# A change to a kernel

A Trainium2 kernel in raw Bass for eight cores. Each change is traced through the code before it is run; then its result is given, and at the end why.

## The inputs

From the reference program:

~~~python
D_MODEL = 1024
BATCH = 8
SEQ = 4096
DEPTH = 1
GRID_W = 64
CTX_LEN = 256
FOURIER_WIDTH = D_MODEL // 2
FOURIER_GROUPS = 4
FOURIER_GROUP_DIM = FOURIER_WIDTH // FOURIER_GROUPS
LRU_WIDTH = D_MODEL
LRU_HEADS = 8
LRU_HEAD_DIM = LRU_WIDTH // LRU_HEADS
LRU_CONV_W = 4
LRU_C = 8.0
N_DIR = 2
D_FF = 2816
N_MOD = 6
RMS_EPS = 1e-6
IN_WIDTH = FOURIER_WIDTH + 2 * LRU_WIDTH + 2 * D_MODEL
def setup_inputs(seed: int = 0) -> dict:
    key = jax.random.key(seed)
    ks = jax.random.split(key, 24)
    f32 = jnp.float32
    L, D, R, F = DEPTH, D_MODEL, LRU_WIDTH, FOURIER_WIDTH
    def nrm(k, shape, scale):
        return jax.random.normal(k, shape, f32) * scale
    a_target = jax.random.uniform(ks[12], (L, N_DIR, R), f32, 0.9, 0.999)
    sig = a_target ** (1.0 / LRU_C)
    lru_lambda = jnp.log(sig) - jnp.log1p(-sig)
    return {
        "x": nrm(ks[0], (BATCH, SEQ, D), 1.0),
        "c": nrm(ks[1], (BATCH, D), 1.0),
        "ctx": nrm(ks[2], (BATCH, CTX_LEN, D), 1.0),
        "c_ctx": nrm(ks[3], (D,), 1.0),
        "mod_w": nrm(ks[4], (L, D, N_MOD * D), 0.5 * D ** -0.5),
        "mod_b": nrm(ks[5], (L, N_MOD * D), 0.02),
        "norm1_g": 1.0 + nrm(ks[6], (L, D), 0.02),
        "norm2_g": 1.0 + nrm(ks[7], (L, D), 0.02),
        "w_in": nrm(ks[8], (L, D, IN_WIDTH), D ** -0.5),
        "lru_conv_w": nrm(ks[9], (L, LRU_CONV_W, R), LRU_CONV_W ** -0.5),
        "lru_conv_b": nrm(ks[10], (L, R), 0.02),
        "lru_ga_w": nrm(ks[11], (L, N_DIR, LRU_HEADS, LRU_HEAD_DIM, LRU_HEAD_DIM), LRU_HEAD_DIM ** -0.5),
        "lru_ga_b": nrm(ks[13], (L, N_DIR, R), 0.02),
        "lru_gx_w": nrm(ks[14], (L, N_DIR, LRU_HEADS, LRU_HEAD_DIM, LRU_HEAD_DIM), LRU_HEAD_DIM ** -0.5),
        "lru_gx_b": nrm(ks[15], (L, N_DIR, R), 0.02),
        "lru_lambda": lru_lambda,
        "w_fourier": nrm(ks[16], (L, F, D), F ** -0.5),
        "w_lru_out": nrm(ks[17], (L, R, D), R ** -0.5),
        "w_o": nrm(ks[18], (L, D, D), D ** -0.5),
        "ffn_w_up": nrm(ks[19], (L, D, 2 * D_FF), D ** -0.5),
        "ffn_conv_w": nrm(ks[20], (L, 3, 3, 2 * D_FF), 1.0 / 3.0),
        "ffn_conv_b": nrm(ks[21], (L, 2 * D_FF), 0.02),
        "ffn_w_down": nrm(ks[22], (L, D_FF, D), D_FF ** -0.5),
        "final_g": 1.0 + nrm(ks[23], (D,), 0.02),
    }
~~~

## The kernel

This version passes the check below. Parts that the changes do not touch are left out, as marked.

~~~python
import itertools
import numpy as np
import ml_dtypes
import concourse.bass as bass
import concourse.mybir as mybir
from concourse.bass_utils import run_bass_kernel_spmd
AF = mybir.ActivationFunctionType
ALU = mybir.AluOpType
F32 = mybir.dt.float32
BF16 = mybir.dt.bfloat16
SB_BASE = 16640
SB_END = 229344
NTOK = 4096
D = 1024
NCTX = 256
DFF = 2816
EPS = 1e-6
YSCALE = float(1.0 / np.sqrt(4096.0 * 128.0))
NB = 8
class Q:
    def __init__(self, e, passed):
        self.e = e
        self.passed = passed
    def wait_ge(self, sem, v):
        if v > 0 and self.passed.get(sem, 0) < v:
            self.passed[sem] = v
            self.e.wait_ge(SEM[sem], v + BASE.get(sem, 0))
SEM = {}
BASE = {}
COUNT = {}
def inc(name, n=1):
    COUNT[name] += n
    return SEM[name], n
def build_program():
    nc = bass.Bass("TRN2", target_bir_lowering=False)
    def din(name, shape, dt=F32):
        return nc.dram_tensor(name, list(shape), dt, kind="ExternalInput").ap()
# ... lines 38 to 66 left out
    out_d = nc.dram_tensor("out", [NTOK, D], F32, kind="ExternalOutput").ap()
    win_s = nc.dram_tensor("win_s", [18, 128, 2048], BF16, kind="Internal").ap()
    wf_s = nc.dram_tensor("wf_s", [4, 128, 1024], BF16, kind="Internal").ap()
    wr_s = nc.dram_tensor("wr_s", [4, 128, 2048], BF16, kind="Internal").ap()
    wo_s = nc.dram_tensor("wo_s", [4, 128, 2048], BF16, kind="Internal").ap()
    wu_s = nc.dram_tensor("wu_s", [22, 128, 2048], BF16, kind="Internal").ap()
    wd_s = nc.dram_tensor("wd_s", [2, 128, 22, 512], BF16, kind="Internal").ap()
    zf_s = nc.dram_tensor("zf_s", [NTOK, 512], BF16, kind="Internal").ap()
    y_s = nc.dram_tensor("y_s", [8, 128, 4, 512], BF16, kind="Internal").ap()
    gate_s = nc.dram_tensor("gate_s", [8, 8, 128, 2, 512], F32, kind="Internal").ap()
    r_s = nc.dram_tensor("r_s", [8, 128, 4096], BF16, kind="Internal").ap()
    h2_s = nc.dram_tensor("h2_s", [128, 8, 2112], BF16, kind="Internal").ap()
    z1_s = nc.dram_tensor("z1_s", [32, 128, 512], BF16, kind="Internal").ap()
    x1_s = nc.dram_tensor("x1_s", [NTOK, D], F32, kind="Internal").ap()
    ps = [nc.alloc_psum_tensor(f"ps{i}", [128, 512], F32) for i in range(8)]
    class Alloc:
        def __init__(self, off):
            self.off = off
        def __call__(self, name, shape, dtype):
            n = 2 if dtype == BF16 else 4
            for d in shape[1:]:
                n *= d
            off, self.off = self.off, self.off + (n + 63) // 64 * 64
            assert self.off <= SB_END, (name, self.off)
            return nc.alloc_sbuf_tensor_at(name, list(shape), dtype, offset=off)
# ... lines 92 to 102 left out
    lcw = sb("lcw", [128, 8, 4], F32)
    lcb = sb("lcb", [128, 8], F32)
    gab = sb("gab", [128, 2, 8], F32)
    gxb = sb("gxb", [128, 2, 8], F32)
# ... lines 107 to 109 left out
    FBQ = sb("FBQ", [128, 44, 4], F32)
    I32 = sb("I32", [128, 32], BF16)
    small = sb("small", [128, 64], F32)
    SEL = sb("SEL", [2, 128], F32)
    EPS_AP = sb("EPS_AP", [128, 1], F32)
    QUARTER = sb("QUARTER", [128, 1], F32)
    G2ROW = sb("G2ROW", [128, D], F32)
    FGROW = sb("FGROW", [128, D], F32)
# ... lines 118 to 120 left out
    GA = sb("GA", [128, 2048], BF16)
    GX = sb("GX", [128, 2048], BF16)
    DYN = (sb.off + 63) // 64 * 64
    HB = [Alloc(DYN + 8192 * i)(f"HB{i}", [128, 8, 512], BF16) for i in range(NB)]
    R_OFF = DYN + 65536
    al = Alloc(R_OFF)
    ZXH = al("ZXH", [128, 4100], BF16)
    late_off = al.off
    WLX = al("WLX", [128, 8, 128], BF16)
    WLY = al("WLY", [128, 8, 128], BF16)
    WLF = [al(f"WLF{i}", [128, 8, 128], BF16) for i in range(2)]
    WLR = [al(f"WLR{i}", [128, 8, 128], BF16) for i in range(2)]
    lru_off = al.off
    LU = al("LU", [128, 4096], F32)
    LUB = al("LUB", [128, 4096], BF16)
    LSET = [(al(f"LR{i}", [128, 1024], F32), al(f"LI{i}", [128, 1024], F32), al(f"LA{i}", [128, 1024], F32)) for i in range(2)]
    LDG = al("LDG", [128, 2, 4, 128], BF16)
    LCAR = al("LCAR", [128, 16], F32)
    GTL = al("GTL", [128, 4096], BF16)
    GR = [al(f"GR{i}", [128, 512], F32) for i in range(4)]
    y_off = al.off
    LH1 = al("LH1", [128, 4096], F32)
    LHB = al("LHB", [128, 1024], F32)
    LSET.append((al("LR2", [128, 1024], F32), al("LI2", [128, 1024], F32), al("LA2", [128, 1024], F32)))
    Y = Alloc(y_off)("Y", [128, 4, 4096], BF16)
# ... lines 146 to 149 left out
    def need(names, soft=False):
        for n in names.split():
            handle, total = free.pop() if free and not soft else (nc.alloc_semaphore(name=n), 0)
            SEM[n], BASE[n], COUNT[n] = handle, total, total
    def over(names):
        for n in names.split():
            free.append((SEM[n], COUNT[n]))
# ... lines 157 to 164 left out
                def _(e):
                    pe(Q(e, passed["pe"]))
            if act:
                @block.scalar
                def _(e):
                    act(Q(e, passed["act"]))
            if dve:
                @block.vector
                def _(e):
                    dve(Q(e, passed["dve"]))
            if pool:
                @block.gpsimd
                def _(e):
                    pool(Q(e, passed["pool"]))
            if sp:
                @block.sync
                def _(e):
                    sp(Q(e, passed["sp"]))
    def act_norm_stats(q, i, xt, junk):
        e, sc = q.e, small[:, (2 * i) % 64:(2 * i) % 64 + 2]
        e.activation(out=junk[:], in_=xt, func=AF.Square, accum_out=sc[:, 0:1]).then_inc(*inc("n_sum"))
        q.wait_ge("n_sum", i + 1)
        e.activation(out=sc[:, 1:2], in_=sc[:, 0:1], func=AF.Sqrt, bias=EPS_AP[:, 0:1], scale=1.0 / D).then_inc(*inc("n_rms"))
    def dve_norm_scale(q, i, xt, xs):
        e, sc = q.e, small[:, (2 * i) % 64:(2 * i) % 64 + 2]
        q.wait_ge("n_rms", i + 1)
        e.reciprocal(out=sc[:, 1:2], in_=sc[:, 1:2]).then_inc(*inc("n_rcp"))
        q.wait_ge("n_rcp", i + 1)
        q.wait_ge("n_tr", 2 * (i - 1))
        e.tensor_scalar(out=xs[i % 2][:], in0=xt, scalar1=sc[:, 1:2], scalar2=None, op0=ALU.mult).then_inc(*inc("n_xs"))
    def pe_norm_transpose(q, i, xs, banks, evicted):
        e = q.e
        q.wait_ge("n_xs", i + 1)
        for half in range(2):
            q.wait_ge("n_eva" if half == 0 else "n_evd", evicted)
            for c in range(4):
                kc = half * 4 + c
                ins = e.transpose(ps[banks[half]][:, c * 128:(c + 1) * 128], xs[i % 2][:, kc * 128:(kc + 1) * 128], identf[:])
            ins.then_inc(*inc("n_tr"))
    def act_norm_evict(q, i, scol, bcol, dst, bank):
        q.wait_ge("n_tr", 2 * i + 1)
        for kc in range(4):
            ins = q.e.activation(out=dst(kc), in_=ps[bank][:, kc * 128:(kc + 1) * 128], func=AF.Identity,
                                 bias=bcol[:, kc:kc + 1], scale=scol[:, kc:kc + 1])
        ins.then_inc(*inc("n_eva"))
    def dve_norm_evict(q, i, scol, bcol, dst, bank):
        q.wait_ge("n_tr", 2 * i + 2)
        for kc in range(4, 8):
            ins = q.e.tensor_scalar(out=dst(kc), in0=ps[bank][:, (kc - 4) * 128:(kc - 3) * 128], scalar1=scol[:, kc:kc + 1],
                                    scalar2=bcol[:, kc:kc + 1], op0=ALU.mult, op1=ALU.add)
        ins.then_inc(*inc("n_evd"))
    need("modin silu rowmm rowcp modmm mrow modtr modcp sel fgt lamt")
    al = Alloc(DYN)
    MW = al("MW", [128, 8, 6144], BF16)
    MROW = al("MROW", [2, 6144], F32)
    MBROW = al("MBROW", [2, 6144], F32)
    CV = al("CV", [128, 8, 2], F32)
    SCB = al("SCB", [128, 8, 2], BF16)
    FGT = al("FGT", [2, D], F32)
# ... lines 224 to 226 left out
    def sp_mod(q):
        e = q.e
        e.dma_start(out=CV[:], in_=cvec_d).then_inc(*inc("modin", 16))
        e.dma_start(out=MBROW[:], in_=modb_d).then_inc(*inc("modin", 16))
        for dst, src in ((identf, idf_d), (identb, idb_d), (cc, cc_d), (n1g, n1g_d), (n2g, n2g_d), (lcw, lcw_d), (lcb, lcb_d),
                         (gab, gab_d), (gxb, gxb_d), (cneg, lam_d), (I32, i32_d), (FBQ, fbq_d)):
            e.dma_start(out=dst[:], in_=src).then_inc(*inc("consts", 16))
        q.wait_ge("sel", 3)
        e.dma_start(out=FGT[0:1, :], in_=fg_d).then_inc(*inc("fgt", 16))
    def convert_win(e, m):
        k = 0 if m < 6 else 1 + (m - 6) // 4
        e.dma_start(out=win_s[m].rearrange("p (kc c) -> p kc c", c=256), in_=win_v[m]).then_inc(*inc(f"cv_win{k}", 16))
    def pool_mod(q):
        e = q.e
        for i in range(6):
            e.dma_start(out=MW[:, :, i * 1024:(i + 1) * 1024], in_=modw_v[:, :, i * 1024:(i + 1) * 1024]).then_inc(*inc(f"mw{i}", 16))
        e.dma_start(out=GA[:], in_=ga_d).then_inc(*inc("gates", 16))
        e.dma_start(out=GX[:], in_=gx_d).then_inc(*inc("gates", 16))
        for m in range(6):
            convert_win(e, m)
    def act_mod(q):
        e = q.e
        q.wait_ge("modin", 32)
        e.activation(out=SCB[:], in_=CV[:], func=AF.Silu).then_inc(*inc("silu"))
        for r, row in enumerate((G1ROW, G2ROW, FGROW)):
            for hc in range(2):
                q.wait_ge("rowmm", 2 * r + hc + 1)
                e.activation(out=row[:, hc * 512:(hc + 1) * 512], in_=ps[3 + hc][:], func=AF.Copy, scale=0.5 if r == 0 else 1.0).then_inc(*inc("rowcp"))
        q.wait_ge("consts", 192)
        e.activation(out=cneg[:], in_=cneg[:], func=AF.Exp, scale=-1.0).then_inc(*inc("lamt"))
        q.wait_ge("lamt", 1)
        e.activation(out=cneg[:], in_=cneg[:], func=AF.Ln, bias=1.0).then_inc(*inc("lamt"))
    def pe_mod(q):
        e = q.e
# ... lines 261 to 310 left out
    WA = al("WA", [128, 6, 8, 256], BF16)
    XA = [al(f"XA{i}", [128, 4, D], F32) for i in range(2)]
    JUNK = al("JUNK", [128, D], BF16)
    XS = [al(f"XS{i}", [128, D], F32) for i in range(2)]
    ZFO = [al(f"ZFO{i}", [128, 4, 512], BF16) for i in range(3)]
# ... lines 316 to 322 left out
    HLC = al("HLC", [128, 8, 256], BF16)
    ZXC = al("ZXC", [128, 8, 260], BF16)
    assert al.off <= R_OFF
    x_v = x_d.rearrange("(b j p) d -> b p j d", p=128, j=4)
    def ctx_dst(j):
        return lambda kc: HLC[:, kc, j * 128:(j + 1) * 128]
    def gate_slot(h):
        return h // 2, 4 + h // 2, slice((h % 2) * 256, (h % 2) * 256 + 256)
    def sp_ctx(q):
        e = q.e
        e.dma_start(out=XA[0][:, 0:2, :], in_=ctx_d.rearrange("(j p) d -> p j d", p=128)).then_inc(*inc("ctx", 16))
        e.dma_start(out=XA[1][:], in_=x_v[0]).then_inc(*inc("xa1", 16))
        q.wait_ge("cv_win0", 96)
        e.dma_start(out=WA[:].rearrange("p m kc c -> p m (kc c)"), in_=win_s[0:6].rearrange("m p f -> p m f")).then_inc(*inc("wa", 16))
# ... lines 337 to 359 left out
    def act_ctx(q):
# ... lines 361 to 369 left out
        for d in range(2):
            q.wait_ge("c_gmm", d + 1)
            q.wait_ge("c_h", 8 * d)
            for h in range(8):
                b_r, b_i, cs_ = gate_slot(h)
                e.activation(out=kR[:, h, :], in_=ps[b_r][:, cs_], func=AF.Tanh, bias=gab[:, d, h:h + 1], scale=0.5).then_inc(*inc("c_tanh"))
                e.activation(out=kI[:, h, :], in_=ps[b_i][:, cs_], func=AF.Tanh, bias=gxb[:, d, h:h + 1], scale=0.5).then_inc(*inc("c_tanh"))
            q.wait_ge("c_tanh", 16 * (d + 1))
            for h in range(8):
                e.activation(out=kA[:, h, :], in_=kR[:, h, :], func=AF.Exp, bias=cnegh[:, d, h:h + 1], scale=cnegh[:, d, h:h + 1]).then_inc(*inc("c_exp"))
            q.wait_ge("c_exp", 16 * d + 8)
            for h in range(8):
                e.activation(out=kR[:, h, :], in_=kR[:, h, :], func=AF.Exp, bias=cneg[:, d, h:h + 1], scale=cneg[:, d, h:h + 1]).then_inc(*inc("c_exp"))
            q.wait_ge("c_exp", 16 * d + 16)
            e.activation(out=kR[:], in_=kR[:], func=AF.Sqrt, bias=QUARTER[:, 0:1], scale=-0.25).then_inc(*inc("c_sq"))
    def dve_ctx(q):
        e = q.e
# ... lines 387 to 391 left out
        for k in range(4):
            q.wait_ge("c_u", 8 * k)
            for h in range(8):
                if k == 0:
                    ins = e.tensor_scalar(out=kU[:, h, :], in0=ZXC[:, h, 0:256], scalar1=lcw[:, h, 0:1], scalar2=lcb[:, h:h + 1], op0=ALU.mult, op1=ALU.add)
                else:
                    ins = e.scalar_tensor_tensor(out=kU[:, h, :], in0=ZXC[:, h, k:k + 256], scalar=lcw[:, h, k:k + 1], in1=kU[:, h, :], op0=ALU.mult, op1=ALU.add)
# ... lines 399 to 416 left out
    def pool_ctx(q):
        q.wait_ge("c_u", 32)
        q.e.tensor_copy(out=kUB[:], in_=kU[:]).then_inc(*inc("c_ub"))
# ... lines 420 to 422 left out
    N_A = 2
    NTILE = 32
    zf_v = zf_s.rearrange("(b j p) d -> b p j d", p=128, j=4)
    def a_dst(n):
        return lambda kc: HB[n // 4][:, kc, (n % 4) * 128:(n % 4 + 1) * 128]
    def a_in(n):
        return XA[(n // 4 + 1) % 2][:, n % 4, :]
    def a_banks(n):
        return (0, 1) if n % 2 == 0 else (2, 3)
    def sp_a(q):
        e = q.e
        def keep(blk):
            q.wait_ge("a_zfd", 4 * blk + 4)
            e.dma_start(out=zf_v[blk], in_=ZFO[blk % 3][:]).then_inc(*inc(f"zf_st{blk % 3}", 16))
# ... lines 437 to 446 left out
        def prepare(n):
            pe_norm_transpose(q, N_A + n, XS, a_banks(n), N_A + n - 1)
# ... lines 449 to 461 left out
    def act_a(q):
        def stats(n):
            q.wait_ge(f"xa{(n // 4 + 1) % 2}", 16 * (n // 8 + 1))
            act_norm_stats(q, N_A + n, a_in(n), JUNK)
        stats(0)
        for n in range(NTILE):
            if n + 1 < NTILE:
                stats(n + 1)
            act_norm_evict(q, N_A + n, S1[:, 0, :], B1[:, 0, :], a_dst(n), a_banks(n)[0])
    def dve_a(q):
        e = q.e
        def keep(n):
            q.wait_ge("a_zfmm", n + 1)
            q.wait_ge(f"zf_st{n // 4 % 3}", 16 * (n // 12))
            e.tensor_copy(out=ZFO[n // 4 % 3][:, n % 4, :], in_=ps[4 + n % 4][:]).then_inc(*inc("a_zfd"))
# ... lines 477 to 490 left out
    def pool_a(q):
        e = q.e
        e.memset(ZXH[:, 0:2], 0.0).then_inc(*inc("zxpad"))
        e.memset(ZXH[:, 4098:4100], 0.0).then_inc(*inc("zxpad"))
        for m in range(6, 18):
            convert_win(e, m)
# ... lines 497 to 501 left out
    ZZ = al("ZZ", [128, 32, 512], BF16)
    FT = al("FT", [128, 17, 512], BF16)
    FK = al("FK", [128, 128], BF16)
    PQB = [al(f"PQB{i}", [128, 2, 256], BF16) for i in range(2)]
    assert al.off <= y_off
    al = Alloc(lru_off)
    TIN = [al(f"TIN{i}", [128, 4, 512], BF16) for i in range(4)]
# ... lines 509 to 512 left out
    Y_V = [Y[:, g, :].rearrange("p (k r) -> p r k", r=32) for g in range(4)]
    units = [(0, 16)] + [(2 * i - 1, 2 * i) for i in range(1, 8)] + [(15,)]
    NEV = 4 * len(units)
    def cos_row(k1):
        return {0: 0, 16: 1}.get(k1, 2 * k1)
    def w_head(panel, h):
        return win_s[panel + h // 2].rearrange("p (kc c) -> p kc c", c=256)[:, :, (h % 2) * 128:(h % 2) * 128 + 128]
# ... lines 520 to 524 left out
        def tin(b):
            e.dma_start(out=TIN[b % 4][:], in_=zin_v[:, 4 * b:4 * b + 4, :]).then_inc(*inc(f"f_in{b % 4}", 16))
# ... lines 527 to 561 left out
        def spectrum(ev):
            u, g = ev // 4, ev % 4
            q.wait_ge("f_pq", ev - 3)
            for i, k1 in enumerate(units[u]):
                f = cos_row(k1)
                q.wait_ge(f"f_z{f // 8}", 16)
                o = ps[ev % 4][:, 256 * i:256 * i + 256]
                pair = k1 not in (0, 16)
                ins = e.matmul(o, lhsT=ZZ[:, f, g * 128:(g + 1) * 128], rhs=FT[:, k1, 0:256], start=True, stop=not pair)
                if pair:
                    ins = e.matmul(o, lhsT=ZZ[:, f + 1, g * 128:(g + 1) * 128], rhs=FT[:, k1, 256:512], start=False, stop=True)
            ins.then_inc(*inc("f_mm"))
# ... lines 574 to 601 left out
        def mirror(ev):
            u, g = ev // 4, ev % 4
            k1 = units[u][0]
            k = len(units[u])
            q.wait_ge("f_cc", ev + 1)
            src = ps[5 + 2 * (ev % 2)][:, 0:128 * k].rearrange("p (i c) -> p i c", c=128)
            dst = Y_V[g][:, 32 - k1 - k + 1:32 - k1 + 1, :][:, ::-1, ::-1]
            e.activation(out=dst, in_=src, func=AF.Copy, scale=YSCALE).then_inc(*inc("f_ya"))
# ... lines 610 to 635 left out
    def pool_f(q):
        e = q.e
        for m in range(4):
            e.dma_start(out=wf_s[m].rearrange("p (kc c) -> p kc c", c=256), in_=wf_v[m]).then_inc(*inc("cv_w3", 16))
        for m in range(4):
            e.dma_start(out=wr_s[m].rearrange("p (kc c) -> p kc c", c=256), in_=wr_v[m]).then_inc(*inc("cv_w3", 16))
        for m in range(4):
            e.dma_start(out=wo_s[m].rearrange("p (kc c) -> p kc c", c=1024), in_=wo_v[m]).then_inc(*inc("cv_w3", 16))
# ... lines 644 to 646 left out
    need("y_st wlx wly wlf0 wlf1 wlr0 wlr1 gst0 gst1 gst2 gst3 rst0 rst1 rst2 rst3 "
         "l_dg l_unit l_eva l_evd l_ub l_gmm l_tanh l_exp l_aa l_sq l_b l_bu l_h l_car l_hs l_ro")
    TH, TW, NH = 1024, 512, 4
    def dirs(h):
        return (0, 1) if h % 2 == 0 else (1, 0)
    def quarters(d):
        return list(range(NH)) if d == 0 else list(range(NH - 1, -1, -1))
    def conv_order(h):
        return list(range(NH)) if h == 0 else quarters(dirs(h - 1)[1])
    def segment(g):
        h, s = g // 8, g % 8
        di, oi = s // 4, s % 4
        d = dirs(h)[di]
        return h, di, d, oi, quarters(d)[oi]
    BESIDE = ("cv cv gf gr gf gr cv cv gf gr gf", "zx gf zx gr zx gr zx gf gr", "zx gr zx zx zx zy zy zy zy", "cv cv gf gr gf cv cv zy zy zy zy")
    SPLIT = (3, 5)
    unit_no, unit_evicted, unit_list = {}, [], {}
    done = {"l_eva": 0, "l_evd": 0}
    def plan(w, kinds):
        h, p = w // 4, w % 4
        out = []
        for kind in kinds.split():
            head = h + 1 if kind == "zx" or (kind == "cv" and p == 3) else h
            if head > 7:
                continue
            k = len([1 for key in unit_no if key[0] == kind and key[1] == head])
            unit_no[kind, head, k] = len(unit_evicted)
            who = "l_evd" if kind in ("cv", "zx") else "l_eva"
            done[who] += 1
            out.append((kind, head, k, len(unit_evicted)))
            unit_evicted.append((who, done[who]))
        unit_list[w] = out
    plan(-1, "cv cv cv cv")
    for w in range(32):
        plan(w, BESIDE[w % 4])
    gate_no = {}
    for w in range(32):
        for kind, head, k, u in unit_list[w]:
            if kind in ("gf", "gr"):
                gate_no[kind, head, k] = len(gate_no)
    def evicted(q, kind, head, k):
        q.wait_ge(*unit_evicted[unit_no[kind, head, k]])
    def computed(q, kind, head, k):
        q.wait_ge("l_unit", unit_no[kind, head, k] + 1)
    def cv_tile(head, k):
        return 2 * conv_order(head)[k // 2] + k % 2
    def zy_tile(head, k):
        return 2 * quarters(dirs(head)[1])[k // 2] + k % 2
    def pe_l(q):
        e = q.e
        q.wait_ge("gates", 32)
        q.wait_ge("zxpad", 2)
        def beside(kind, head, k, u):
            if u >= 4:
                q.wait_ge(*unit_evicted[u - 4])
            bank = ps[4 + u % 4]
            if kind == "cv":
                q.wait_ge("l_dg", head + 1)
                if head > 0:
                    evicted(q, "zx", head, 7)
                c0 = cv_tile(head, k) * TW
                for tap in range(4):
                    ins = e.matmul(bank[:], lhsT=LDG[:, head % 2, tap, :], rhs=ZXH[:, c0 + tap:c0 + tap + TW], start=tap == 0, stop=tap == 3)
                ins.then_inc(*inc("l_unit"))
                return
            if kind == "zx":
                q.wait_ge("wlx", 16 * head)
                w, tile = WLX, k
            elif kind == "zy":
                q.wait_ge("wly", 16 * (head + 1))
                w, tile = WLY, zy_tile(head, k)
            elif kind == "gf":
                q.wait_ge(f"wlf{head % 2}", 16 * (head // 2 + 1))
                w, tile = WLF[head % 2], k
            else:
                q.wait_ge(f"wlr{head % 2}", 16 * (head // 2 + 1))
                w, tile = WLR[head % 2], k
            for kc in range(8):
                ins = e.matmul(bank[:], lhsT=w[:, kc, :], rhs=HB[tile][:, kc, :], start=kc == 0, stop=kc == 7)
            ins.then_inc(*inc("l_unit"))
        def gate_step(n):
            h, di, d, oi, hf = segment(n // 2)
            gs = slice((d * 8 + h) * 128, (d * 8 + h + 1) * 128)
            c0 = hf * TH + (n % 2) * TW
            q.wait_ge("l_ub", 4 * h + conv_order(h).index(hf) + 1)
            b = 2 * (n % 2)
            q.wait_ge("l_tanh", 2 * (n - 2) + 1)
            e.matmul(ps[b][:], lhsT=GA[:, gs], rhs=LUB[:, c0:c0 + TW], start=True, stop=True).then_inc(*inc("l_gmm"))
            q.wait_ge("l_tanh", 2 * (n - 2) + 2)
            e.matmul(ps[b + 1][:], lhsT=GX[:, gs], rhs=LUB[:, c0:c0 + TW], start=True, stop=True).then_inc(*inc("l_gmm"))
        for unit in unit_list[-1]:
            beside(*unit)
        for w in range(32):
            units = unit_list[w]
            gate_step(4 * w)
            gate_step(4 * w + 1)
            for unit in units[:SPLIT[0]]:
# ... lines 744 to 750 left out
    def act_l(q):
        e = q.e
        def tanh_step(n):
            g = n // 2
            h, di, d, oi, hf = segment(g)
            r_, i_, a_ = LSET[g % 3]
            b = 2 * (n % 2)
            ts_ = slice((n % 2) * TW, (n % 2 + 1) * TW)
            q.wait_ge("l_h", g - 2)
            if g == 2:
                q.wait_ge("y_st", 64)
            q.wait_ge("l_gmm", 2 * n + 1)
            e.activation(out=r_[:, ts_], in_=ps[b][:], func=AF.Tanh, bias=gab[:, d, h:h + 1], scale=0.5).then_inc(*inc("l_tanh"))
            q.wait_ge("l_gmm", 2 * n + 2)
            e.activation(out=i_[:, ts_], in_=ps[b + 1][:], func=AF.Tanh, bias=gxb[:, d, h:h + 1], scale=0.5).then_inc(*inc("l_tanh"))
        def decay(g):
            h, di, d, oi, hf = segment(g)
            r_, i_, a_ = LSET[g % 3]
            q.wait_ge("l_tanh", 4 * g + 4)
            e.activation(out=a_[:], in_=r_[:], func=AF.Exp, bias=cnegh[:, d, h:h + 1], scale=cnegh[:, d, h:h + 1]).then_inc(*inc("l_exp"))
        def root(g):
            r_ = LSET[g % 3][0]
            q.wait_ge("l_aa", g + 1)
            e.activation(out=r_[:], in_=r_[:], func=AF.Sqrt, bias=QUARTER[:, 0:1], scale=-0.25).then_inc(*inc("l_sq"))
        def gate(kind, head, k, u):
            n = gate_no[kind, head, k]
            q.wait_ge("l_unit", u + 1)
            q.wait_ge(f"gst{n % 4}", 16 * (n // 4))
            e.activation(out=GR[n % 4][:], in_=ps[4 + u % 4][:], func=AF.Tanh, scale=0.5).then_inc(*inc("l_eva"))
        def gelu(head, k, u):
            q.wait_ge("l_unit", u + 1)
            for i in range(4):
                q.wait_ge(f"rst{i}", 16 * head)
            c0 = zy_tile(head, k) * TW
            e.activation(out=GTL[:, c0:c0 + TW], in_=ps[4 + u % 4][:], func=AF.Gelu_apprx_tanh).then_inc(*inc("l_eva"))
        for w in range(32):
            units = unit_list[w]
            tanh_step(4 * w)
            tanh_step(4 * w + 1)
            decay(2 * w)
            for kind, head, k, u in units[:SPLIT[0]]:
                if kind in ("gf", "gr"):
                    gate(kind, head, k, u)
            tanh_step(4 * w + 2)
            for kind, head, k, u in units[SPLIT[0]:SPLIT[1]]:
                if kind in ("gf", "gr"):
                    gate(kind, head, k, u)
            tanh_step(4 * w + 3)
            decay(2 * w + 1)
            for kind, head, k, u in units[SPLIT[1]:]:
                if kind in ("gf", "gr"):
                    gate(kind, head, k, u)
            root(2 * w)
            root(2 * w + 1)
            for kind, head, k, u in units:
                if kind == "zy":
                    gelu(head, k, u)
    def dve_l(q):
        e = q.e
        def keep(kind, head, k, u):
            q.wait_ge("l_unit", u + 1)
            if kind == "zx":
                e.tensor_copy(out=ZXH[:, 2 + k * TW:2 + (k + 1) * TW], in_=ps[4 + u % 4][:]).then_inc(*inc("l_evd"))
                return
            ti = cv_tile(head, k)
            if head > 0:
                q.wait_ge("l_bu", 8 * (head - 1) + 4 + k // 2 + 1)
                q.wait_ge("l_ub", 4 * head)
            e.tensor_scalar(out=LU[:, ti * TW:(ti + 1) * TW], in0=ps[4 + u % 4][:], scalar1=lcb[:, head:head + 1], scalar2=None,
                            op0=ALU.add).then_inc(*inc("l_evd"))
        def square(g):
            r_, i_, a_ = LSET[g % 3]
            q.wait_ge("l_exp", g + 1)
            e.tensor_tensor(out=r_[:], in0=a_[:], in1=a_[:], op=ALU.mult).then_inc(*inc("l_aa"))
        def drive(g):
            h, di, d, oi, hf = segment(g)
            r_, i_, a_ = LSET[g % 3]
            q.wait_ge("l_sq", g + 1)
            e.scalar_tensor_tensor(out=i_[:], in0=i_[:], scalar=1.0, in1=r_[:], op0=ALU.add, op1=ALU.mult).then_inc(*inc("l_b"))
            q.wait_ge("l_b", g + 1)
            pos = conv_order(h).index(hf)
            evicted(q, "cv", h, 2 * pos + 1)
            e.tensor_tensor(out=i_[:], in0=i_[:], in1=LU[:, hf * TH:(hf + 1) * TH], op=ALU.mult).then_inc(*inc("l_bu"))
        def scan(g):
            h, di, d, oi, hf = segment(g)
            r_, i_, a_ = LSET[g % 3]
            t0 = hf * TH
            q.wait_ge("l_bu", g + 1)
            out = LH1[:, t0:t0 + TH] if di == 0 else LHB[:]
            if oi == 0:
                init = H0[:, d, h:h + 1]
            elif di == 0:
                init = LH1[:, t0 - 1:t0] if d == 0 else LH1[:, t0 + TH:t0 + TH + 1]
            else:
                init = LCAR[:, 0:1]
# ... lines 846 to 860 left out
        def both(g):
            h, di, d, oi, hf = segment(g)
            if di == 0:
                return
            t0 = hf * TH
            q.wait_ge("l_h", g + 1)
            if oi < NH - 1:
                edge = LHB[:, TH - 1:TH] if d == 0 else LHB[:, 0:1]
                e.tensor_copy(out=LCAR[:, 0:1], in_=edge).then_inc(*inc("l_car"))
            e.tensor_tensor(out=LH1[:, t0:t0 + TH], in0=LH1[:, t0:t0 + TH], in1=LHB[:], op=ALU.add).then_inc(*inc("l_hs"))
        for unit in unit_list[-1]:
            keep(*unit)
        for w in range(33):
            units = [u for u in unit_list[w] if u[0] in ("cv", "zx")] if w < 32 else []
            if w > 0:
                drive(2 * w - 2)
# ... lines 877 to 886 left out
                keep(*unit)
            if w < 32:
                square(2 * w + 1)
            if w > 0:
                both(2 * w - 1)
    def pool_l(q):
        e = q.e
        def diag(h):
            if h >= 2:
                computed(q, "cv", h - 2, 7)
            e.tensor_tensor(out=LDG[:, h % 2], in0=identb[:].unsqueeze(1).broadcast_to([128, 4, 128]),
                            in1=lcw[:, h, :].unsqueeze(2).broadcast_to([128, 4, 128]), op=ALU.mult).then_inc(*inc("l_dg"))
        def cast(h, pos):
            hf = conv_order(h)[pos]
            evicted(q, "cv", h, 2 * pos + 1)
            if h > 0:
                q.wait_ge("l_gmm", 4 * (8 * (h - 1) + 4 + pos) + 4)
            e.tensor_copy(out=LUB[:, hf * TH:(hf + 1) * TH], in_=LU[:, hf * TH:(hf + 1) * TH]).then_inc(*inc("l_ub"))
        def product(h, oi):
            hf = quarters(dirs(h)[1])[oi]
            t0 = hf * TH
            evicted(q, "zy", h, 2 * oi + 1)
            q.wait_ge("l_hs", 4 * h + oi + 1)
            e.tensor_tensor(out=GTL[:, t0:t0 + TH], in0=GTL[:, t0:t0 + TH], in1=LH1[:, t0:t0 + TH], op=ALU.mult).then_inc(*inc("l_ro"))
        def convert(n):
            if n < 22:
                e.dma_start(out=wu_s[n].rearrange("p (kc c) -> p kc c", c=256), in_=wu_v[n]).then_inc(*inc("cv_wu", 16))
            elif n < 44:
                hc, m = (n - 22) // 11, (n - 22) % 11
                e.dma_start(out=wd_s[hc][:, 2 * m:2 * m + 2, :], in_=wd_v[hc][:, 2 * m:2 * m + 2, :]).then_inc(*inc("cv_wd", 16))
        diag(0)
        cast(0, 0)
        cast(0, 1)
        for w in range(33):
            h, p = w // 4, w % 4
            if p == 0:
                for pos in (2, 3):
                    if h < 8:
                        cast(h, pos)
                    if h > 0:
                        product(h - 1, pos)
            if p == 1 and h + 1 < 8:
                diag(h + 1)
            if p == 3:
                for pos in (0, 1):
                    if h + 1 < 8:
                        cast(h + 1, pos)
                    product(h, pos)
            convert(2 * w)
            convert(2 * w + 1)
    def sp_l(q):
        e = q.e
        def gate_weights(h):
            if h >= 2:
                computed(q, "gf", h - 2, 7)
                computed(q, "gr", h - 2, 7)
            e.dma_start(out=WLF[h % 2][:], in_=w_head(10, h)).then_inc(*inc(f"wlf{h % 2}", 16))
            e.dma_start(out=WLR[h % 2][:], in_=w_head(14, h)).then_inc(*inc(f"wlr{h % 2}", 16))
        def gelu_weights(h):
            if h > 0:
                computed(q, "zy", h - 1, 7)
            e.dma_start(out=WLY[:], in_=w_head(6, h)).then_inc(*inc("wly", 16))
        def x_weights(h):
            if h > 1:
                computed(q, "zx", h - 1, 7)
            e.dma_start(out=WLX[:], in_=w_head(2, h)).then_inc(*inc("wlx", 16))
        def result(h, oi):
            hf = quarters(dirs(h)[1])[oi]
            q.wait_ge("l_ro", 4 * h + oi + 1)
            e.dma_start(out=r_s[h][:, hf * TH:(hf + 1) * TH], in_=GTL[:, hf * TH:(hf + 1) * TH]).then_inc(*inc(f"rst{oi}", 16))
        for i in range(1, 4):
            q.wait_ge(f"cv_win{i}", 64)
        gate_weights(0)
        for g in range(4):
            e.dma_start(out=y_s.rearrange("b p g c -> g p b c")[g], in_=Y[:, g, :].rearrange("p (b c) -> p b c", c=512)).then_inc(*inc("y_st", 16))
        x_weights(1)
        gelu_weights(0)
        for w in range(32):
            h, p = w // 4, w % 4
            if p == 0 and h + 1 < 8:
                gate_weights(h + 1)
            for kind, head, k, u in unit_list[w]:
                if kind in ("gf", "gr"):
                    n = gate_no[kind, head, k]
                    evicted(q, kind, head, k)
                    e.dma_start(out=gate_s[k, head][:, 0 if kind == "gf" else 1, :], in_=GR[n % 4][:]).then_inc(*inc(f"gst{n % 4}", 16))
            if p == 0 and h > 0:
                result(h - 1, 2)
                result(h - 1, 3)
            if p == 2 and h + 2 < 8:
                x_weights(h + 2)
            if p == 3:
                if h + 1 < 8:
                    gelu_weights(h + 1)
                result(h, 0)
                result(h, 1)
        result(7, 2)
        result(7, 3)
        for i in range(4):
            q.wait_ge(f"gst{i}", 16 * 32)
            q.wait_ge(f"rst{i}", 16 * 8)
    stage(pe_l, act_l, dve_l, pool_l, sp_l)
    over("y_st wlx wly wlf0 wlf1 wlr0 wlr1 gst0 gst1 gst2 gst3 rst0 rst1 rst2 rst3 "
         "l_dg l_unit l_eva l_evd l_ub l_gmm l_tanh l_exp l_aa l_sq l_b l_bu l_h l_car l_hs l_ro")
    need("wf_in wr_in0 wr_in1 wr_in2 wr_in3 wo_in yb0 yb1 rb0 rb1 gg0 gg1 gg2 gg3 xq0 xq1 xq2 xq3 xq4 xq5 "
         "b_mm b_gt b_mg b_omm b_og b_x1 b_sum b_rms b_rcp b_xs b_tr b_ev")
# ... lines 993 to 995 left out
    WF = al("WF", [128, 4, 4, 256], BF16)
    WR = al("WR", [128, 4, 8, 256], BF16)
    WO = al("WO", [128, 8, 1024], BF16)
    YB = [al(f"YB{i}", [128, 4, 512], BF16) for i in range(2)]
    RB = [al(f"RB{i}", [128, 8, 512], BF16) for i in range(2)]
    GG = [al(f"GG{i}", [128, 2, 512], F32) for i in range(4)]
    XQ = [al(f"XQ{i}", [128, D], F32) for i in range(6)]
    MG = [Alloc(ga_off)("MG0", [128, 8, 512], BF16), al("MG1", [128, 8, 512], BF16)]
    GT = [al(f"GT{i}", [128, 512], F32) for i in range(2)]
    XSB = [al(f"XSB{i}", [128, D], F32) for i in range(2)]
    JUNKB = al("JUNKB", [128, D], BF16)
    HST = [al(f"HST{i}", [128, 8, 4, 128], BF16) for i in range(2)]
    HAL = al("HAL", [128, 8, 64], BF16)
    x_q = x_d.rearrange("(q p) d -> q p d", p=128)
    x1_q = x1_s.rearrange("(rp cp i j) d -> i rp cp j d", rp=2, cp=2, i=32)
    NSTEP = 8 * NB
    def b_scratch(n):
        return small[:, (2 * n) % 64:(2 * n) % 64 + 2]
    def sp_b(q):
        e = q.e
        def rows_y(blk):
            if blk >= 2:
                q.wait_ge("b_mm", 16 * (blk - 1))
            e.dma_start(out=YB[blk % 2][:], in_=y_s[blk]).then_inc(*inc(f"yb{blk % 2}", 16))
        def rows_r(blk):
            if blk >= 2:
                q.wait_ge("b_mm", 16 * (blk - 1))
            e.dma_start(out=RB[blk % 2][:], in_=r_s.rearrange("h p (b c) -> b p h c", c=512)[blk]).then_inc(*inc(f"rb{blk % 2}", 16))
        def gates(t):
            if t >= 4:
                q.wait_ge("b_mg", t - 3)
            e.dma_start(out=GG[t % 4][:], in_=gate_s[t // 8, t % 8]).then_inc(*inc(f"gg{t % 4}", 16))
        def tokens(n):
            if n >= 6:
                q.wait_ge(f"x1st{n % 6}", 64 * (n // 6))
                q.wait_ge("b_xs", n - 5)
            e.dma_start(out=XQ[n % 6][:], in_=x_q[n]).then_inc(*inc(f"xq{n % 6}", 16))
# ... lines 1033 to 1085 left out
    def act_b(q):
        e = q.e
        def stats(n):
            sc = b_scratch(n)
            q.wait_ge("b_x1", 2 * n + 2)
            e.activation(out=JUNKB[:], in_=XQ[n % 6][:], func=AF.Square, accum_out=sc[:, 0:1]).then_inc(*inc("b_sum"))
            q.wait_ge("b_sum", n + 1)
            e.activation(out=sc[:, 1:2], in_=sc[:, 0:1], func=AF.Sqrt, bias=EPS_AP[:, 0:1], scale=1.0 / D).then_inc(*inc("b_rms"))
        def rows(n):
            for half in range(2):
# ... lines 1096 to 1098 left out
                for c in range(4):
# ... lines 1100 to 1107 left out
                    if n == 15:
                        e.activation(out=HAL[:, kc, :].rearrange("p (c j) -> p c j", c=2), in_=pairs[:, 1], func=AF.Identity, bias=bc, scale=sc)
                    if n == 16:
                        e.activation(out=H2[:, kc, 2048:2112].rearrange("p (c j) -> p c j", c=2), in_=pairs[:, 0], func=AF.Identity, bias=bc, scale=sc)
                    ins = e.activation(out=dst, in_=pairs, func=AF.Identity, bias=bc, scale=sc)
                ins.then_inc(*inc("b_ev"))
        e.dma_start(out=WF[:].rearrange("p m kc c -> p m (kc c)"), in_=wf_s.rearrange("m p f -> p m f")).then_inc(*inc("wf_in", 16))
# ... lines 1115 to 1156 left out
        def store(n):
            q.wait_ge("b_x1", 2 * n + 2)
            for rp in range(2):
                for cp in range(2):
                    e.dma_start(out=x1_q[n, rp, cp], in_=XQ[n % 6][64 * rp + cp:64 * rp + 64:2, :]).then_inc(*inc(f"x1st{n % 6}", 64 // 4))
        def later_rows(blk):
            q.wait_ge("b_ev", 2 * (4 * blk + 4))
            for p in range(4):
                c0 = 512 * p + 128 * (blk - 4)
                e.dma_start(out=h2_s[:, :, c0:c0 + 128], in_=HST[blk % 2][:, :, p, :]).then_inc(*inc(f"hst{blk % 2}", 16))
# ... lines 1167 to 1182 left out
    PL = 17 * 33
    RGP = 4
    need("h2_in w0 w1 w2 w3 w4 w5 w6 w7 u_pad u_mm u_act u_dve u_dma v_dg v_mm v_gelu v_p p_dma0 p_dma1 d_mm d_og d_x1 o_sum o_rms o_rcp o_out")
    al = Alloc(g_off)
    DG = [al(f"DG{i}", [128, 64, 32], BF16) for i in range(3)]
    assert al.off <= DYN
    al = Alloc(h2_end)
    FCQ = al("FCQ", [128, 44, 64], BF16)
    PB = al("PB", [128, 22, 2048], BF16)
    U = al("U", [128, 2, 4, PL], BF16)
    RG = [al(f"rgn{i}", [128, 2048], BF16) for i in range(RGP)]
    WUP = [t[:].rearrange("p (kc c) -> p kc c", c=256) for t in RG]
    dn_off = al.off
    UT = [al(f"UT{i}", [128, 2, 4, PL], BF16) for i in range(2)]
    P = [al(f"P{i}", [128, 4, 512], BF16) for i in range(2)]
    GTG = [al(f"GTG{i}", [128, 512], F32) for i in range(2)]
    dn_end = al.off
    al = Alloc(dn_off)
    XR = [al(f"XR{i}", [128, D], F32) for i in range(5)]
    JUNKN = al("JUNKN", [128, D], BF16)
    DT = [al(f"DT{i}", [128, 512], F32) for i in range(2)]
    WDH = [al("wdh0", [128, 4, 512], BF16)]
    al = Alloc(g_off)
    WDH += [al(f"wdh{i}", [128, 4, 512], BF16) for i in range(1, 4)]
    WDP = [t[:].rearrange("p (kc c) -> p kc c", c=512) for t in RG] + WDH
    SOUT = small
    def x1_rows(half, n):
        q_, iq = n // 4, n % 4
        return q_ * 1024 + (16 * half + 4 * iq) * 32
    out_v = out_d.rearrange("(i rp j cp) d -> rp cp i j d", rp=2, j=32, cp=2)
    def down_banks(u):
        return [4 * (u % 2) + j for j in range(4)]
    def u_use(s, k):
        return 9 * s + k
    def u_done(q, use):
        if use >= 0:
            if use % 2 == 0:
                q.wait_ge("u_act", use // 2 + 1)
            else:
                q.wait_ge("u_dve", (use + 1) // 2)
    def u_evict(q, s, k, copy):
        half = s // 22
        use = u_use(s, k)
        bank = ps[use % 4]
# ... lines 1227 to 1242 left out
    def place(key, slot, used):
        slot_fills[slot] += 1
        panel_at[key] = (slot, 16 * slot_fills[slot])
        panel_after[key] = slot_user[slot]
        slot_user[slot] = used
# ... lines 1248 to 1255 left out
        def up_panel(half, cp, wi):
            slot, _ = panel_at["up", half, cp, wi]
            after = panel_after["up", half, cp, wi]
            if after:
                q.wait_ge(*after)
            if half == 0:
                q.wait_ge("cv_wu", 352)
            e.dma_start(out=RG[slot][:], in_=wu_s[wi * 11 + cp]).then_inc(*inc(f"w{slot}", 16))
        def down_panel(half, u, g):
            nc_ = min(4, 22 - 4 * g)
            slot, _ = panel_at["down", half, u, g]
            after = panel_after["down", half, u, g]
            if after:
                q.wait_ge(*after)
            if slot >= 4:
                q.wait_ge("v_mm", 176 * (half + 1))
                q.wait_ge("v_p", 88 * (half + 1))
            q.wait_ge("cv_wd", 352)
            e.dma_start(out=WDP[slot][:, 0:nc_, :], in_=wd_s[u % 2][:, 4 * g:4 * g + nc_, :]).then_inc(*inc(f"w{slot}", 16))
        def turn_u(s):
            for k in range(9):
                u_done(q, u_use(s, k))
            q.wait_ge("v_mm", 8 * (s - 1))
            if s == 22:
                down_over(q)
            for g in range(4):
                for p in range(4):
                    e.dma_start(out=UT[s % 2][32 * p:32 * p + 32, :, g, :], in_=U[32 * g:32 * g + 32, :, p, :]).then_inc(*inc("u_dma", 16))
        def turn_p(s):
            c = s % 22
            q.wait_ge("v_p", 4 * s + 4)
            if c == 0:
                q.wait_ge("d_mm", 176 * (s // 22))
            for g in range(4):
                for p in range(4):
                    e.dma_start(out=PB[32 * g:32 * g + 32, c, 512 * p:512 * p + 512], in_=P[s % 2][32 * p:32 * p + 32, g, :]).then_inc(*inc(f"p_dma{s % 2}", 16))
# ... lines 1292 to 1311 left out
    def pe_g(q):
# ... lines 1313 to 1352 left out
        def down(half, u):
# ... lines 1354 to 1359 left out
            for c in range(22):
                if u == 0 and c == 21:
                    q.wait_ge("p_dma1", 256 * 11 * (half + 1))
                elif u == 0 and c == 1:
                    q.wait_ge("p_dma1", 256 * (11 * (half + 1) - 1))
                slot, full = panel_at["down", half, u, c // 4]
# ... lines 1366 to 1378 left out
    def out_tile(half, j):
        return 16 * half + j
    def down_over(q):
        q.wait_ge("o_out", 16)
        for i in range(5):
            q.wait_ge(f"os{i}", 64 * len([t for t in range(16) if t % 5 == i]))
    def act_g(q):
        e = q.e
        def copy(dst, src):
            return e.activation(out=dst, in_=src, func=AF.Copy)
        def ends(half, u):
            for j in range(4):
                t = out_tile(half, 4 * (u // 2) + j)
                sc = SOUT[:, 32 + (2 * t) % 32:32 + (2 * t) % 32 + 2]
                q.wait_ge("d_x1", 4 * (8 * half + u) + j + 1)
                q.wait_ge("o_out", t - 8)
                e.activation(out=JUNKN[:], in_=XR[t % 5][:], func=AF.Square, accum_out=sc[:, 0:1]).then_inc(*inc("o_sum"))
                q.wait_ge("o_sum", t + 1)
                e.activation(out=sc[:, 1:2], in_=sc[:, 0:1], func=AF.Sqrt, bias=EPS_AP[:, 0:1], scale=1.0 / D).then_inc(*inc("o_rms"))
        for half in range(2):
            for c in range(23):
# ... lines 1400 to 1404 left out
                if c > 0:
                    s -= 1
                    for g in range(4):
# ... lines 1408 to 1410 left out
                        if s == 22:
                            down_over(q)
                        e.activation(out=GTG[n % 2][:], in_=ps[4 + 2 * (g % 2)][:], func=AF.Gelu_apprx_tanh, bias=FBQ[:, s % 22, g:g + 1]).then_inc(*inc("v_gelu"))
            if half == 0:
                for u in range(2, 8, 2):
# ... lines 1416 to 1422 left out
        def copy(dst, src):
            return e.tensor_copy(out=dst, in_=src)
        def residual(half, u):
            hc = u % 2
            hs = slice(hc * 512, (hc + 1) * 512)
            for j in range(4):
                o = 4 * (8 * half + u) + j
                t = out_tile(half, 4 * (u // 2) + j)
                q.wait_ge("d_mm", 22 * (8 * half + u) + 22)
                q.wait_ge("d_x1", o - 1)
                e.tensor_tensor(out=DT[o % 2][:], in0=ps[down_banks(u)[j]][:], in1=G2ROW[:, hs], op=ALU.mult).then_inc(*inc("d_og"))
                q.wait_ge("d_og", o + 1)
                q.wait_ge(f"xr{t % 5}", 16 * (t // 5 + 1))
                e.tensor_tensor(out=XR[t % 5][:, hs], in0=XR[t % 5][:, hs], in1=DT[o % 2][:], op=ALU.add).then_inc(*inc("d_x1"))
        def ends(half, u):
            for j in range(4):
                t = out_tile(half, 4 * (u // 2) + j)
                rc = SOUT[:, 32 + (2 * t) % 32 + 1:32 + (2 * t) % 32 + 2]
                q.wait_ge("o_rms", t + 1)
                e.reciprocal(out=rc, in_=rc).then_inc(*inc("o_rcp"))
                q.wait_ge("o_rcp", t + 1)
                e.scalar_tensor_tensor(out=XR[t % 5][:], in0=XR[t % 5][:], scalar=rc, in1=FGROW[:], op0=ALU.mult, op1=ALU.mult).then_inc(*inc("o_out"))
# ... lines 1445 to 1475 left out
        def diag(s, wi):
            d = 2 * s + wi
            q.wait_ge("v_mm", 8 * ((d - 3) // 2) + (7 if d % 2 == 1 else 8))
            e.tensor_tensor(out=DG[d % 3][:], in0=I32[:].unsqueeze(1).broadcast_to([128, 64, 32]),
                            in1=FCQ[:, 2 * (s % 22) + wi, :].unsqueeze(2).broadcast_to([128, 64, 32]), op=ALU.mult).then_inc(*inc("v_dg"))
        def residual_in(half, j):
            t = out_tile(half, j)
            if t >= 5:
                q.wait_ge(f"os{t % 5}", 64 * (t // 5))
            r0 = x1_rows(half, j)
            e.dma_start(out=XR[t % 5][:], in_=x1_s[r0:r0 + 128, :]).then_inc(*inc(f"xr{t % 5}", 16))
        def result(half, j):
            t = out_tile(half, j)
            ch, iq = j // 4, j % 4
            q.wait_ge("o_out", t + 1)
            for i in range(4):
                e.dma_start(out=out_v[ch // 2, ch % 2, 16 * half + 4 * iq + i], in_=XR[t % 5][32 * i:32 * i + 32, :]).then_inc(*inc(f"os{t % 5}", 16))
# ... lines 1493 to 1521 left out
_CONSTS = {}
def _consts():
# ... lines 1524 to 1534 left out
    C, S = np.cos(ang), np.sin(ang)
# ... lines 1536 to 1541 left out
    _CONSTS["i32"] = np.tile(np.eye(32, dtype=np.float32), (4, 1)).astype(bf)
    return _CONSTS
def _patch_taps(w):
    w = w.reshape(3, 3, 2, 22, 4, 32)
    t = np.zeros((2, 2, 32, 22, 2, 4, 2, 2, 2, 2), np.float32)
    for pr, pc, a, b, ro, co in itertools.product(range(2), repeat=6):
        dr, dc = 2 * a - 1 + pr - ro, 2 * b - 1 + pc - co
        if abs(dr) <= 1 and abs(dc) <= 1:
            t[pr, pc, :, :, :, :, a, b, ro, co] = w[dr + 1, dc + 1].transpose(3, 1, 0, 2)
    return np.ascontiguousarray(t.reshape(128, 44, 64))
def make_in_maps(x, c, ctx, c_ctx, mod_w, mod_b, norm1_g, norm2_g, w_in, lru_conv_w, lru_conv_b,
# ... lines 1553 to 1555 left out
    K = _consts()
    col8 = lambda v: f(np.asarray(v).reshape(8, 128).T)
    p28 = lambda v: f(np.asarray(v).reshape(2, 8, 128).transpose(2, 0, 1))
    shared = {
        "mod_w": f(mod_w[0]),
        "mod_b2": f(np.tile(np.asarray(mod_b[0]).reshape(1, -1), (2, 1))),
# ... lines 1562 to 1572 left out
        "fbq": f(np.tile(np.asarray(ffn_conv_b[0]).reshape(44, 4, 32).transpose(2, 0, 1), (4, 1, 1))),
# ... lines 1574 to 1589 left out
_NC = {}
def kernel(**inputs):
    if "nc" not in _NC:
        _NC["nc"] = build_program()
    in_maps = make_in_maps(**inputs)
    res = run_bass_kernel_spmd(_NC["nc"], in_maps, core_ids=list(range(8)))
    out = np.stack([np.asarray(r["out"]) for r in res.results], axis=0)
    return out.astype(np.float32)
~~~

## The check

Each version is built for the chip and then run in the instruction-level simulator with its race detector on. The run must end, and the outputs must be finite and agree with the reference within bounds. A version can fail by a data race, a semaphore race, a deadlock, NaN or inf, wrong values, a read of memory that it has not written, or a refusal by the build. The simulator fills memory that was never written with NaN and refuses most reads of bytes that still belong to an earlier tile.

## Change 1, to the kernel above

~~~diff
--- before.py
+++ after.py
@@ -728,7 +728,7 @@
             h, di, d, oi, hf = segment(n // 2)
             gs = slice((d * 8 + h) * 128, (d * 8 + h + 1) * 128)
             c0 = hf * TH + (n % 2) * TW
-            q.wait_ge("l_ub", 4 * h + conv_order(h).index(hf) + 1)
+            q.wait_ge("l_ub", 8 * h + 2 * conv_order(h).index(hf) + 2)
             b = 2 * (n % 2)
             q.wait_ge("l_tanh", 2 * (n - 2) + 1)
             e.matmul(ps[b][:], lhsT=GA[:, gs], rhs=LUB[:, c0:c0 + TW], start=True, stop=True).then_inc(*inc("l_gmm"))
@@ -783,22 +783,36 @@
                 q.wait_ge(f"rst{i}", 16 * head)
             c0 = zy_tile(head, k) * TW
             e.activation(out=GTL[:, c0:c0 + TW], in_=ps[4 + u % 4][:], func=AF.Gelu_apprx_tanh).then_inc(*inc("l_eva"))
+        def cast(head, k, u):
+            ti = cv_tile(head, k)
+            q.wait_ge("l_unit", u + 1)
+            if head > 0:
+                q.wait_ge("l_gmm", 4 * (8 * (head - 1) + 4 + k // 2) + 4)
+            e.activation(out=LUB[:, ti * TW:(ti + 1) * TW], in_=ps[4 + u % 4][:], func=AF.Identity, bias=lcb[:, head:head + 1]).then_inc(*inc("l_ub"))
+        for kind, head, k, u in unit_list[-1]:
+            cast(head, k, u)
         for w in range(32):
             units = unit_list[w]
             tanh_step(4 * w)
             tanh_step(4 * w + 1)
             decay(2 * w)
             for kind, head, k, u in units[:SPLIT[0]]:
-                if kind in ("gf", "gr"):
+                if kind == "cv":
+                    cast(head, k, u)
+                elif kind in ("gf", "gr"):
                     gate(kind, head, k, u)
             tanh_step(4 * w + 2)
             for kind, head, k, u in units[SPLIT[0]:SPLIT[1]]:
-                if kind in ("gf", "gr"):
+                if kind == "cv":
+                    cast(head, k, u)
+                elif kind in ("gf", "gr"):
                     gate(kind, head, k, u)
             tanh_step(4 * w + 3)
             decay(2 * w + 1)
             for kind, head, k, u in units[SPLIT[1]:]:
-                if kind in ("gf", "gr"):
+                if kind == "cv":
+                    cast(head, k, u)
+                elif kind in ("gf", "gr"):
                     gate(kind, head, k, u)
             root(2 * w)
             root(2 * w + 1)
@@ -813,9 +827,9 @@
                 e.tensor_copy(out=ZXH[:, 2 + k * TW:2 + (k + 1) * TW], in_=ps[4 + u % 4][:]).then_inc(*inc("l_evd"))
                 return
             ti = cv_tile(head, k)
+            q.wait_ge("l_ub", 8 * head + k + 1)
             if head > 0:
                 q.wait_ge("l_bu", 8 * (head - 1) + 4 + k // 2 + 1)
-                q.wait_ge("l_ub", 4 * head)
             e.tensor_scalar(out=LU[:, ti * TW:(ti + 1) * TW], in0=ps[4 + u % 4][:], scalar1=lcb[:, head:head + 1], scalar2=None,
                             op0=ALU.add).then_inc(*inc("l_evd"))
         def square(g):
@@ -896,12 +910,6 @@
                 computed(q, "cv", h - 2, 7)
             e.tensor_tensor(out=LDG[:, h % 2], in0=identb[:].unsqueeze(1).broadcast_to([128, 4, 128]),
                             in1=lcw[:, h, :].unsqueeze(2).broadcast_to([128, 4, 128]), op=ALU.mult).then_inc(*inc("l_dg"))
-        def cast(h, pos):
-            hf = conv_order(h)[pos]
-            evicted(q, "cv", h, 2 * pos + 1)
-            if h > 0:
-                q.wait_ge("l_gmm", 4 * (8 * (h - 1) + 4 + pos) + 4)
-            e.tensor_copy(out=LUB[:, hf * TH:(hf + 1) * TH], in_=LU[:, hf * TH:(hf + 1) * TH]).then_inc(*inc("l_ub"))
         def product(h, oi):
             hf = quarters(dirs(h)[1])[oi]
             t0 = hf * TH
@@ -915,23 +923,17 @@
                 hc, m = (n - 22) // 11, (n - 22) % 11
                 e.dma_start(out=wd_s[hc][:, 2 * m:2 * m + 2, :], in_=wd_v[hc][:, 2 * m:2 * m + 2, :]).then_inc(*inc("cv_wd", 16))
         diag(0)
-        cast(0, 0)
-        cast(0, 1)
         for w in range(33):
             h, p = w // 4, w % 4
             if p == 0:
-                for pos in (2, 3):
-                    if h < 8:
-                        cast(h, pos)
-                    if h > 0:
-                        product(h - 1, pos)
+                if h > 0:
+                    product(h - 1, 2)
+                    product(h - 1, 3)
             if p == 1 and h + 1 < 8:
                 diag(h + 1)
             if p == 3:
-                for pos in (0, 1):
-                    if h + 1 < 8:
-                        cast(h + 1, pos)
-                    product(h, pos)
+                product(h, 0)
+                product(h, 1)
             convert(2 * w)
             convert(2 * w + 1)
     def sp_l(q):
~~~

### Trace

1. The hunks in order.
 - `gate_step` in `pe_l`: the `l_ub` target becomes `8h + 2*pos + 2`; it reads LUB.
 - `act_l`: a new `cast` reads `ps[4 + u % 4]`, writes 512 columns of LUB, waits on `l_unit` and `l_gmm`, and increments `l_ub`. It is called for `unit_list[-1]` and for every cv unit in the three slices.
 - `keep` in `dve_l`: a new wait `l_ub >= 8*head + k + 1`; the old `4*head` wait is removed.
 - `pool_l`: `cast` and its calls go, with its waits on `l_evd` and `l_gmm`; `product` and `diag` stay.

2. Numbering of `l_ub`. `plan(-1, ...)` has h = -1 and p = 3, so its cv units are head 0, k = 0..3, u = 0..3. Window 0 adds head 0, k = 4..7. Window 3 gives head 1, k = 0..3 and window 4 gives k = 4..7. ACT visits the slices in list order, so cast number `8*head + k + 1` is the one for (head, k). The last head has k = 4..7 in window 28, total 64. In window 31 `head > 7` skips the cv units, so no cast for head 8 exists. All increments now come from ACT alone, whose queue the Trainium skill calls strict FIFO. A second engine meeting these waits is excluded on the printed lines.

3. Does the gate matmul read finished LUB? `cv_tile(head, k) = 2*conv_order(head)[k//2] + k%2`, so quarter position pos is filled by k = 2pos and 2pos+1, counts up to `8h + 2pos + 2`. For h = 0, pos 0: 2. For h = 1, conv_order is 3,2,1,0; segment 8 has d = 1, hf = 3, pos 0, target 10 = casts k 0 and 1 of head 1, which write tiles 6 and 7, columns 3072..4095. `c0 = 3*1024 + (n%2)*512` lies there. Segment 63 targets at most 64. Every value is reachable and exact.

4. Can the new cast overwrite LUB while the previous head still reads it? For head 1, k = 0, the wait is `4*(0 + 4 + 0) + 4 = 20`. Each segment has two steps of two `l_gmm` increments, four in all; 20 means segments 0..4 are done. Segment 4 is head 0, di = 1, d = 1, quarter 3, the quarter about to be written. For k = 6, 7 the target is 32, segment 7, quarter 0, which `conv_order(1)[3]` names. Matmuls complete in program order per the skill, so the count covers the earlier reads too.

5. The PSUM bank: ACT and DVE both read `ps[4 + u % 4]` for a cv unit. The Trainium skill (PSUM) says two engines on one bank and quadrant collide, reads included. The ACT cast waits `l_unit >= u + 1`, then increments `l_ub` on its own completion. DVE `keep` waits `l_ub >= 8*head + k + 1`, precisely that cast, before its `tensor_scalar`. PE refills the bank for u+4 after `q.wait_ge(*unit_evicted[u - 4])`, an `l_evd` count made after the DVE read, hence after the ACT read too. Order is PE, ACT, DVE, PE, so no overlap remains.

6. Removed wait: `l_ub >= 4*head` guarded LU against the Pool's read. After the change LU has only the DVE reader in `drive`, and `l_bu >= 8*(head-1) + 4 + k//2 + 1` still stands for that. The Pool's remaining reads: `product` waits on `evicted(zy)` and `l_hs`; `diag` on `computed(cv)`. Neither borrowed the cast's waits on the printed lines. The wait protecting LH1 against a later scan lies in the omitted part of `scan`, which the diff does not touch.

7. Deadlock, start: ACT issues casts u = 0..3 before `tanh_step(0)`. PE runs units 0..3 first with no `u >= 4` wait, needing `l_dg` from `diag(0)` and `zxpad`. So `l_unit` reaches 4, `l_ub` reaches 4, and `gate_step(0)` with target 2 runs. DVE keeps follow the casts. No cycle.

8. Deadlock, windows 3 and 4. Window 3 list: cv cv gf | gr gf | cv cv zy zy zy zy. PE unit index 0 follows `gate_step(13)`, and its bank predecessor is a zy of window 2 evicted by ACT earlier. ACT reaches cast k = 0 after `decay(6)`; its `l_gmm` target 20 was made in window 2 (segment 4). k = 2, 3 at indices 5, 6 need 24, segment 5, also window 2. Units 9 and 10 (zy) need the DVE keeps of 5 and 6, which need casts ACT issues before `root(6)` and before any gelu. Window 4, cv at 0, 1, 6, 7, needs 28 and 32, segments 6 and 7 of window 3. Gate targets there: segment 8 needs 10, segment 9 needs 12, all cast in window 3; window 5's segments 10 and 11 need 14 and 16, cast in window 4.

9. Does the DVE block ACT through `keep`? `tanh_step(4w+2)` has g = 2w+1 and waits `l_h >= 2w-1`, which is `scan(2w-2)` of DVE window w. Casts at indices 5 to 7 stand behind that tanh. If a keep of those units stood before `scan(2w-2)` on DVE, ACT and DVE would wait on each other. The order between `drive(2w-2)` and the last keeps is left out. It is constrained, though: in window 4, cv index 7 reuses the bank of index 3, a gr evicted by ACT after `tanh_step(4w+2)`. So the passing code already needed `scan(2w-2)` before that keep, and the final printed keep loop sits after the omitted lines. The last keeps precede `square(2w+1)`, which needs only `decay(2w+1)`; ACT `root(2w)` and `root(2w+1)` come after all casts. The placement of index 5 and 6 of window 3 is unseen, but follows the same loop. No cycle shows.

10. Operands and values. `activation` with Identity, PSUM fp32 in, bf16 SBUF out, bias a `[128,1]` column of `lcb` in SBUF: the form `act_norm_evict` uses with the same function. `lcb` is loaded under the `consts` semaphore in the mod stage. The value is the conv sum plus bias rounded to bf16, what the Pool copy of LU gave. `cast` inside `act_l` reads `cv_tile`, defined in the outer scope. LUB's bytes lie below `y_off`, so the pending `y_st` stores of Y do not touch them. No memory grows.

11. Weighing: the riskiest new access is the second reader of the cv bank, closed by `q.wait_ge("l_ub", 8 * head + k + 1)` in `keep`. Next is the LUB overwrite, closed by the `l_gmm` target. What remains open is DVE's unseen order, where only a deadlock could enter. The forecast is that the version passes.

Verdict before the run: it passes the check (chance of passing: 87 in 100).

### Result

The version passed the check. It also gave the right result on a Trainium2 chip.

## Why change 1 passed

A near version failed with a data race:

~~~text
PsumBankConflict: PSUM bank conflict (core 0): DVE READ(ps4) and the earlier Activation READ(ps4) both use PSUM bank 4, partitions 0-31, and nothing orders them: the earlier instruction is Activation instruction #376 and engine DVE is only synchronized with Activation instructions through #375.
Prior Instruction I-6441 : ACT Activation out=[dt.bfloat16@LUB_87_set:[[4096, 128], [1, 512]]] in=[dt.float32@ps4_set:[[512, 128], [1, 512]], dt.float32@lcb_54_set:[[8, 128], [1, 1]], 1, 0] func=ActivationFunctionType.Identity  update:S[sel]++1
[cut]
~~~

From that version to this one:

~~~diff
--- before.py
+++ after.py
@@ -685,5 +685,4 @@
             if kind in ("gf", "gr"):
                 gate_no[kind, head, k] = len(gate_no)
-    cast_no = {unit_no["cv", head, k]: 8 * head + k for head in range(8) for k in range(8)}
     def evicted(q, kind, head, k):
         q.wait_ge(*unit_evicted[unit_no[kind, head, k]])
@@ -701,6 +700,4 @@
             if u >= 4:
                 q.wait_ge(*unit_evicted[u - 4])
-                if u - 4 in cast_no:
-                    q.wait_ge("l_ub", cast_no[u - 4] + 1)
             bank = ps[4 + u % 4]
             if kind == "cv":
@@ -831,4 +828,5 @@
                 return
             ti = cv_tile(head, k)
+            q.wait_ge("l_ub", 8 * head + k + 1)
             if head > 0:
                 q.wait_ge("l_bu", 8 * (head - 1) + 4 + k // 2 + 1)
~~~

The change gives each conv bank a second reader. ACT's `cast` and DVE's `keep` both read `ps[4 + u % 4]`, and the Trainium skill (PSUM) says two engines on one bank and quadrant at once collide, reads against reads included. So the two reads must be ordered against each other, besides being ordered against PE's refill.

The line that does it is `q.wait_ge("l_ub", 8 * head + k + 1)` in `keep`. Only ACT increments `l_ub`, once per cast in (head, k) order, so that count is reached by the very cast that reads the same bank. PE's older wait on `unit_evicted[u - 4]` then covers both readers, because the DVE eviction follows the ACT read.

The near version put its wait in PE instead: `q.wait_ge("l_ub", cast_no[u - 4] + 1)` before the refill. That protected the bank from PE, but let both readers start at the same `l_unit` count. The message names that pair: a DVE read of ps4 and an Activation read of ps4, with DVE synchronized only through Activation instruction #375 while the read is #376. Moving the wait into `keep` supplies the missing edge.

The trace in hindsight. The forecast was right. Step 5 decided it: PE, ACT, DVE, PE on each conv bank, with reads counted as conflicting.

Step 8 says "`l_gmm` target 20 was made in window 2 (segment 4)" and "24, segment 5, also window 2". `gate_step(4 * w)` with `segment(n // 2)` puts two segments in a window, so segment 4 is in window 2 and segment 5 is too; those hold. Its "window 5's segments 10 and 11 need 14 and 16" holds also.

Step 9 rested on left-out lines of `dve_l`, where the keeps stand relative to the scans. The pass settles that open doubt: no deadlock in the simulator, and the separate chip run gave the right result.

To carry over. When a change gives a PSUM bank a second reader on another engine, check that the two reads are ordered against each other, because a wait that only holds back the refilling matmul leaves them free to collide.
